# A change to a kernel

A Trainium2 kernel in Tile. Each change is traced through the code before it is run; then its result is given, and at the end why.

## The inputs

From the reference program:

~~~python
D_MODEL = 1024
BATCH = 1
SEQ = 2048
DEPTH = 1
D_MIX = D_MODEL
D_ATTN = D_MIX // 2
HEAD_DIM = 64
N_HEADS = D_ATTN // HEAD_DIM
N_KV_HEADS = 2
Q_PER_KV = N_HEADS // N_KV_HEADS
D_KV = N_KV_HEADS * HEAD_DIM
WINDOW = 128
BLOCK = 128
D_SSM = D_MIX - D_ATTN
SSM_GROUP = 16
N_SSM_GROUPS = D_SSM // SSM_GROUP
STATE = 64
D_IN = D_ATTN + 2 * D_KV + D_SSM
N_EXPERTS = 32
TOP_K = 4
D_FF = D_MODEL
SWIGLU_LIMIT = 7.0
SWIGLU_ALPHA = 1.702
EPS = 1e-6
NEG_INF = -1e30
kernel_name = "hybrid_swa_s5_moe_adaln_block"
~~~

The reference program's inputs, by name, type and shape:

~~~text
x: float32 [1, 2048, 1024]
c: float32 [1, 1024]
w_ada: float32 [1, 1024, 6144]
b_ada: float32 [1, 6144]
norm_mix: float32 [1, 1024]
w_in: float32 [1, 1024, 1280]
b_in: float32 [1, 1280]
q_norm: float32 [1, 64]
k_norm: float32 [1, 64]
sinks: float32 [1, 8]
lam_re: float32 [1, 32, 64]
lam_im: float32 [1, 32, 64]
log_dt: float32 [1, 32]
b_re: float32 [1, 32, 64, 16]
b_im: float32 [1, 32, 64, 16]
c_re: float32 [1, 32, 16, 64]
c_im: float32 [1, 32, 16, 64]
d_skip: float32 [1, 512]
w_glu: float32 [1, 512, 512]
b_glu: float32 [1, 512]
attn_out_norm: float32 [1, 512]
ssm_out_norm: float32 [1, 512]
w_out: float32 [1, 1024, 1024]
norm_ffn: float32 [1, 1024]
w_router: float32 [1, 1024, 32]
b_router: float32 [1, 32]
w_gate_up: float32 [1, 32, 1024, 2048]
b_gate_up: float32 [1, 32, 2048]
w_down: float32 [1, 32, 1024, 1024]
b_down: float32 [1, 32, 1024]
~~~

## The kernel

This version passes the check below. Parts that the changes do not touch are left out, as marked.

~~~python
import math
from contextlib import ExitStack
import numpy as np
import concourse.bass as bass
import concourse.tile as tile
from concourse import mybir
from concourse.bass import ds
from concourse._compat import with_exitstack
F32 = mybir.dt.float32
F16 = mybir.dt.float16
I32 = mybir.dt.int32
U32 = mybir.dt.uint32
# ... lines 13 to 16 left out
T = 2048
D = 1024
NT = T // 128
KD = D // 128
HQ, HKV, DH = 8, 2, 64
DQ, DKV, DU = 512, 128, 512
DIN = DQ + 2 * DKV + DU
# ... lines 24 to 74 left out
        if st in pos:
# ... lines 76 to 78 left out
        if st in pos:
# ... lines 80 to 129 left out
            p = ps.tile([128, 8, 128], F16, name="py")
# ... lines 131 to 236 left out
            py = pyL if last else [ps.tile([128, 512], F32, name="py" if t % 2 == 0 else ("pg", "pu")[h]) for h in range(2)]
# ... lines 238 to 336 left out
def hybrid_block_kernel(ctx: ExitStack, tc: tile.TileContext, a, out, dbg=None, stop=None):
# ... lines 338 to 340 left out
    at_d = nc.dram_tensor("attn_scratch", [T, 2 * DQ], F16, kind="Internal").ap()
# ... lines 342 to 357 left out
def mixer(mix: ExitStack, tc, ctx, a, out, u_d, at_d, h2s, tbl, bgd, id16, g2b, mask, rows, ex, dbg, stop):
# ... lines 359 to 364 left out
    def flat(t):
        n = len(t.shape)
        return t if n == 2 else t.rearrange("p a b -> p (a b)") if n == 3 else t.rearrange("p a b c -> p (a b c)")
# ... lines 368 to 378 left out
    def newton(pool, m, tag, fill=()):
        n = m.shape[1]
        v, y, t = (pool.tile([128, n], F32, name=tag + s) for s in "vyt")
        def other():
            if fill:
                fill.pop(0)()
        V.tensor_scalar(v, m, EPS, None, op0=OP.add)
        other()
        V.tensor_scalar(t.bitcast(I32), v.bitcast(I32), 1, None, op0=OP.logical_shift_right)
        V.tensor_scalar(v, v, -0.5, None, op0=OP.mult)
        V.tensor_scalar(y.bitcast(I32), t.bitcast(I32), -1.0, float(0x5F3759DF), op0=OP.mult, op1=OP.add)
        other()
        for _ in range(3):
            if n == 1:
                V.scalar_tensor_tensor(t, y, v, y, op0=OP.mult, op1=OP.mult)
            else:
                V.tensor_tensor(t, y, y, op=OP.mult)
                other()
                V.tensor_tensor(t, t, v, op=OP.mult)
            other()
            V.scalar_tensor_tensor(y, t, 1.5, y, op0=OP.add, op1=OP.mult)
            other()
        return y
# ... lines 402 to 428 left out
    gkb, gq, snk = TTf[:, 3840:3840 + DH], TTf[:, 3904:3904 + DH], TTf[:, 3968:3968 + HQ]
    aw = aph.enter_context(tc.tile_pool(name="aw", bufs=1))
    sc = aw.tile([128, D], F16, name="sc")
# ... lines 432 to 437 left out
    st = [dict() for _ in range(NT)]
    def load_x(i):
        if i < NT:
# ... lines 441 to 455 left out
    def small_loads():
# ... lines 457 to 465 left out
        for dst, src, n in ((gq, a["q_norm"], DH), (gkb, a["k_norm"], DH), (snk, a["sinks"], HQ)):
# ... lines 467 to 782 left out
    def transpose_x(i):
        st[i]["xT"] = []
        for q_, src in enumerate((xh, xl)):
# ... lines 786 to 788 left out
            d = aw.tile([128, KD, 128], F16, name=f"xT{q_}", bufs=2)
            (A.activation(flat(d), p, AF.Copy) if q_ == 0 else V.tensor_copy(flat(d), p))
# ... lines 791 to 799 left out
    m0 = aw.tile([128, 2], F32, name="m0")
# ... lines 801 to 808 left out
    for n, _ in enumerate(af):
# ... lines 810 to 817 left out
        if n == 6:
            rs0 = newton(aw, m0, "n0")
# ... lines 820 to 834 left out
    V.scalar_tensor_tensor(gkb, gkb, 1.0 / math.sqrt(DH), gq, op0=OP.mult, op1=OP.mult)
    prep.close()
    ap_ = aph.enter_context(tc.tile_pool(name="ap", bufs=1, side="right", reuse_waits="tile"))
    def new_ms():
        return aw.tile([128, 12], F32, name="ms", bufs=2)
# ... lines 840 to 849 left out
    def proj_q(i):
        p = proj(i, 0, 512)
        st[i]["qk"] = qk = ap_.tile([128, 10, DH], F32, name="qk")
        V.scalar_tensor_tensor(qk[:, 0:8].rearrange("p h d -> p (h d)"), p, 1 / SW, biasb[:, 0:512], op0=OP.mult, op1=OP.add)
    def proj_kv(i, ms):
# ... lines 855 to 857 left out
        sq = ap_.tile([128, 10, DH], F32, name="sq")
        A.activation(sq, qk, AF.Square, scale=1 / 8.0)
        vt = ap_.tile([128, DKV], F32, name="vt")
        V.scalar_tensor_tensor(vt, p[:, 128:256], 1 / SW, biasb[:, 640:768], op0=OP.mult, op1=OP.add)
        st[i]["vh"], st[i]["vl"] = ap_.tile([128, DKV], F16, name="vh", bufs=4), ap_.tile([128, DKV], F16, name="vl", bufs=4)
# ... lines 863 to 865 left out
    def proj_u(i):
        p = proj(i, 768, 1280)
        ut = ap_.tile([128, DU], F32, name="ut")
        V.scalar_tensor_tensor(ut, p, 1 / SW, biasb[:, 768:1280], op0=OP.mult, op1=OP.add)
        nc.sync.dma_start(u_d[i * 128:(i + 1) * 128, :], ut)
    def norm_qk(i, r10):
        qk = st[i]["qk"]
        V.tensor_tensor(qk, qk, r10[:, :, None].to_broadcast([128, 10, DH]), op=OP.mult)
        G.tensor_tensor(qk[:, 8:10], qk[:, 8:10], gkb[:, None, :].to_broadcast([128, 2, DH]), op=OP.mult)
        st[i]["qs"] = qs = ap_.tile([128, HQ, 2, DH], F16, name="qs")
        A.activation(qs[:, :, 0], qk[:, 0:8], AF.Copy)
        st[i]["ks"] = ks = ap_.tile([128, HKV, 2, 2, DH], F16, name="ks")
        for kv in range(HKV):
            kb = qk[:, 8 + kv, None, :].to_broadcast([128, 2, DH])
            G.tensor_copy(ks[:, kv, 0], kb)
            G.tensor_tensor(ks[:, kv, 1], kb, ks[:, kv, 0], op=OP.subtract)
    def split_q(i):
        qk, qs = st[i]["qk"], st[i]["qs"]
        V.tensor_tensor(qs[:, :, 1], qk[:, 0:8], qs[:, :, 0], op=OP.subtract)
    def transpose_qk(i, eng=None):
        qs, ks = st[i]["qs"], st[i]["ks"]
        pq = bank(F16)
        for h in range(HQ):
            PE.transpose(pq[:, h * 128:h * 128 + 128], qs[:, h].rearrange("p a d -> p (a d)"), id16)
        st[i]["qT"] = qT = ap_.tile([128, HQ, 128], F16, name="qT")
        (V.tensor_copy(flat(qT), pq) if eng else A.activation(flat(qT), pq, AF.Copy))
        pk = bank(F16)
        for kv in range(HKV):
            for q_ in range(2):
                PE.transpose(pk[:, (kv * 2 + q_) * 128:(kv * 2 + q_) * 128 + 128], ks[:, kv, q_].rearrange("p a d -> p (a d)"), id16)
        st[i]["kT"] = kT = ap_.tile([128, HKV, 2, 128], F16, name="kT", bufs=3)
        V.tensor_copy(flat(kT), pk[:, :512])
    def blocks(i):
        return (i - 1, i) if i else (i,)
    def scores(i):
        w_ = 128 * len(blocks(i))
        st[i]["S"] = S_ = ap_.tile([128, HQ, 256], F32, name="S")
        st[i]["mx"] = mx = aw.tile([128, HQ], F32, name="mx")
        mk = (mask if w_ == 256 else mask[:, 1:2]).rearrange("p b k -> p (b k)")
        st[i]["max"] = []
        for hh in range(HQ // 2):
            p = bank()
            for h2 in range(2):
                h = hh * 2 + h2
                for bi, b in enumerate(blocks(i)):
                    for q_ in range(2):
                        PE.matmul(p[:, h2 * 256 + bi * 128:h2 * 256 + bi * 128 + 128], st[i]["qT"][:, h], st[b]["kT"][:, h // 4, q_],
                                  start=q_ == 0, stop=q_ == 1)
            for h2 in range(2):
                h = hh * 2 + h2
                st[i]["max"].append(lambda h=h, p=p, o=h2 * 256: V.tensor_tensor_reduce(
                    out=S_[:, h, :w_], in0=p[:, o:o + w_], in1=mk, scale=1.0, scalar=snk[:, h:h + 1],
                    op0=OP.add, op1=OP.max, accum_out=mx[:, h:h + 1]))
    def softmax_max(i):
        nb = aw.tile([128, HQ], F32, name="nb")
        V.tensor_scalar(nb, st[i]["mx"], -1.0, LN, op0=OP.mult, op1=OP.add)
        es = aw.tile([128, HQ], F32, name="es")
        V.tensor_tensor(es, snk, nb, op=OP.add)
        st[i]["sm"] = nb, aw.tile([128, HQ], F32, name="den", bufs=2), es
    def softmax_exp(i):
        w_ = 128 * len(blocks(i))
        S_ = st[i]["S"]
        nb, den, es = st[i]["sm"]
        for h in range(HQ):
            A.activation(S_[:, h, :w_], S_[:, h, :w_], AF.Exp, bias=nb[:, h:h + 1], accum_out=den[:, h:h + 1])
        A.activation(es, es, AF.Exp)
    def softmax_hi(i):
        w_ = 128 * len(blocks(i))
        st[i]["p"] = ph, pl = ap_.tile([128, HQ, 256], F16, name="ph"), ap_.tile([128, HQ, 256], F16, name="pl")
        A.activation(ph[:, :, :w_], st[i]["S"][:, :, :w_], AF.Copy)
    def softmax_end(i):
        w_ = 128 * len(blocks(i))
        nb, den, es = st[i]["sm"]
        ph, pl = st[i]["p"]
        V.tensor_tensor(den, den, es, op=OP.add)
        V.reciprocal(den, den)
        V.tensor_tensor(pl[:, :, :w_], st[i]["S"][:, :, :w_], ph[:, :, :w_], op=OP.subtract)
        st[i]["den"] = den
    def transpose_p(i):
        st[i]["PT"] = {}
        for bi in range(len(blocks(i))):
            for q_, src in enumerate(st[i]["p"]):
                p = bank(F16)
                for h in range(HQ):
                    PE.transpose(p[:, h * 128:h * 128 + 128], src[:, h, bi * 128:bi * 128 + 128], id16)
                d = ap_.tile([128, HQ, 128], F16, name=f"PT{bi}{q_}")
                (A.activation(flat(d), p, AF.Copy) if q_ == 0 else V.tensor_copy(flat(d), p))
                st[i]["PT"][bi, q_] = d
    def pv(i):
        po = bank()
        nb_ = len(blocks(i))
        for h in range(HQ):
            n = 0
            for bi, b in enumerate(blocks(i)):
                for pq_, vq in PASS:
                    PE.matmul(po[:, h * 64:h * 64 + 64], st[i]["PT"][bi, pq_][:, h],
                              st[b]["vl" if vq else "vh"][:, (h // 4) * 64:(h // 4) * 64 + 64], start=n == 0, stop=n == nb_ * 3 - 1)
                    n += 1
        st[i]["po"] = po
    def pv_end(i, ms):
        po = st[i]["po"]
        st[i]["o"] = o = ap_.tile([128, 10, DH], F32, name="qk")[:, :HQ] if i == NT - 1 else ap_.tile([128, HQ, DH], F32, name="o")
        V.tensor_tensor(o, po.rearrange("p (h d) -> p h d", h=HQ), st[i]["den"][:, :, None].to_broadcast([128, HQ, DH]), op=OP.mult)
        A.activation(sc[:, :512], o.rearrange("p h d -> p (h d)"), AF.Square, scale=1 / math.sqrt(DQ), accum_out=ms)
        if "attn" in dbg:
# ... lines 971 to 977 stand in the diff
    def ada_second():
        def load(n):
            c, k0 = n // 4, n % 4 * 2
            w = g2b.rearrange("p (k d) -> p k d", k=2)
            nc.sync.dma_start(w, a["w_ada"][0, k0 * 128:k0 * 128 + 256, 2 * D + c * 512:2 * D + c * 512 + 512]
                              .rearrange("(k p) d -> p k d", p=128))
            return w
        w = load(0)
        yield
        for c in range(8):
            acc = ap_.tile([128, 512], F32, name="acc")
            for k in range(KD):
                if k == 0:
                    V.tensor_scalar(acc, w[:, 0], cs[:, 0:1], None, op0=OP.mult)
                else:
                    V.scalar_tensor_tensor(acc, w[:, k % 2], cs[:, k:k + 1], acc, op0=OP.mult, op1=OP.add)
                if k % 2 and 4 * c + k // 2 < 31:
                    w = load(4 * c + k // 2 + 1)
                    yield
            pend.append((c, acc))
            yield
            while pend:
                yield
            V.tensor_tensor(mod2[:, c * 4:c * 4 + 4], mcol[0][:, 0:4], cols[:, 48 + c * 4:52 + c * 4], op=OP.add)
            if c == 5:
                V.scalar_tensor_tensor(mod2[:, 16:24], mod2[:, 16:24], 1.0, cols[:, 16:24], op0=OP.add, op1=OP.mult)
            yield
    pend, mcol = [], [None]
    def mod_columns():
        if pend:
            c, acc = pend.pop()
            mcol[0] = pm = bank()
            for b in range(4):
                PE.matmul(pm[:, b:b + 1], acc[:, b * 128:(b + 1) * 128], ones32[:, 0:1], start=True, stop=True)
    NB = 4
    NS_ = 2 * NP // NB
    us = x4[:3]
    def y_load(hf):
        nc.sync.dma_start(yb[hf], u_d[hf * HALF:(hf + 1) * HALF, :].rearrange("(c t) d -> c t d", t=LC))
    def toeplitz():
        dv = x4[2][:, :512].rearrange("p (g h) -> p g h", h=GH)
        kt = Kt.rearrange("q p j h -> q (p j) h")
        G.tensor_tensor(dv, id32[:, None, 112:].to_broadcast([128, NG, GH]), Dc[:, :, None].to_broadcast([128, NG, GH]), op=OP.mult)
        G.tensor_tensor(kt, kt, dv, op=OP.add)
        shi, sh = x4[2][:, 512:864], xl.bitcast(F32)[:, :352]
        G.iota(shi.bitcast(I32), pattern=[[1, 352]], base=-112, channel_multiplier=-1)
        V.tensor_scalar(sh, shi.bitcast(I32), 0.0, None, op0=OP.is_equal)
        for t in range(LC):
            d = 7 - t
            px = bank()
            PE.matmul(px, sh[:, 112 + 16 * d:240 + 16 * d], Kt.rearrange("q p j h -> q (p j h)"), start=True, stop=True)
            dst, src = TT[:, :, :, t, :].rearrange("q p j h -> q (p j) h"), px.rearrange("q (g h) -> q g h", h=GH)
            (A.activation(dst, src, AF.Copy) if t % 2 else V.tensor_copy(dst, src))
            yield
    sb = [dict() for _ in range(NS_)]
    def s_load(n):
        hf, b = divmod(n, NP // NB)
        ur = x4[3].rearrange("p (g t h) -> p g t h", g=8, t=LC)
        A.activation(ur, yb[hf][:, :, b * 8 * GH:(b + 1) * 8 * GH].rearrange("p t (g h) -> p g t h", h=GH), AF.Copy)
    def s_turn(n):
        sb[n]["U"] = U = us[n % 4].rearrange("p (a j c) -> p a j c", a=NB, j=2)
        ur = x4[3].rearrange("p (g t h) -> p g t h", g=8, t=LC)
        for i2 in range(2):
            p = bank()
            for i in range(4):
                PE.transpose(p[:, i * 128:i * 128 + 128], ur[:, i2 * 4 + i].rearrange("p t h -> p (t h)"), id32)
            A.activation(U[:, i2 * 2:i2 * 2 + 2].rearrange("p a j c -> p (a j c)"), p, AF.Copy)
    ad = ada_second()
    for _ in range(8):
        next(tables)
    ms = new_ms()
    G.memset(ms, 1.0)
    square_x(2, ms[:, 10:11])
    have = lambda j: 0 <= j < NT
    def more():
        next(ad, None)
        next(tables, None)
    for i in range(NT):
        nms = new_ms()
        if i < 2 or i > NT - 5:
            G.memset(nms, 1.0)
        proj_q(i)
        if i and have(i + 1):
            split_x(i + 1)
        if have(i + 3):
            square_x(i + 3, nms[:, 10:11])
        if have(i - 1):
            transpose_qk(i - 1)
        mod_columns()
        if have(i - 3):
            pv(i - 3)
        if have(i - 2):
            softmax_end(i - 2)
        if have(i - 3):
            pv_end(i - 3, ms[:, 11:12])
        more()
        proj_kv(i, ms)
        if i and have(i + 1):
            transpose_x(i + 1)
        mxs = []
        if have(i - 1):
            scores(i - 1)
            mxs = st[i - 1]["max"]
            mxs.pop(0)()
        V.tensor_reduce(ms[:, 0:10], st[i]["sq"], axis=AX.X, op=OP.add)
        first = mxs[:4]
        y = newton(aw, ms, "nw", first)
        run(f() for f in first)
        if have(i + 2):
            gain_x(i + 2, y[:, 10:11])
            shift_x(i + 2, G)
        norm_qk(i, y[:, 0:10])
        if i >= 7:
            next(ad, None)
        run(f() for f in mxs[4:5])
        next(tables, None)
        split_q(i)
        run(f() for f in mxs[5:])
        if have(i - 1):
            softmax_max(i - 1)
        more()
        proj_u(i)
        if have(i - 2):
            transpose_p(i - 2)
        if have(i - 3):
            store_o(i - 3, y[:, 11:12])
        if have(i - 1):
            softmax_exp(i - 1)
        if have(i - 1):
            softmax_hi(i - 1)
        load_x(i + 4)
        if i == NT - 1:
            y_load(0)
        more()
        ms = nms
    tp_ = toeplitz()
    def shift(n):
        for _ in range(n):
            next(tp_, None)
    mod_columns()
    transpose_qk(15, V)
    pv(13)
# ... lines 1120 to 1153 stand in the diff
    if stop == "A":
        return
    op_ = outw.enter_context(tc.tile_pool(name="outw", bufs=1, reuse_waits="tile"))
    woh = [op_.tile([128, KD, D], F16, name=f"wo{q_}") for q_ in range(2)]
    bgl = op_.tile([128, DU], F32, name="bgl")
    sw = tabs.enter_context(tc.tile_pool(name="sw", bufs=2, side="right", reuse_waits="tile"))
    us.append(sw.tile([128, D], F32, name="u3", bufs=1))
    carry = [sw.tile([128, NP], F32, name=f"carry{q_}", bufs=1) for q_ in range(2)]
    bcast_load(bgl, a["b_glu"], DU, nc.sync)
    def mod_row(dst, i, h, new):
        dg = new()
        for b in range(4):
            V.tensor_scalar(dg[:, b * 128:b * 128 + 128], id32, mod2[:, i * 8 + h * 4 + b:i * 8 + h * 4 + b + 1], None, op0=OP.mult)
        yield
        pz = bank()
        PE.matmul(pz, ones32, dg[:, :512], start=True, stop=True)
        A.activation(dst[:, h * 512:h * 512 + 512], pz, AF.Copy)
    g1b = sw.tile([128, D], F32, name="g1b", bufs=1)
    bgu = xl.bitcast(F32).rearrange("p (e j q) -> p e j q", j=8, q=2)
    gcs = sw.tile([128, KD], F32, name="gcs", bufs=1)
    V.tensor_scalar(gcs, cols[:, 24:32], SW, None, op0=OP.mult)
    def wst():
        return sw.tile([128, D], F32, name="wst", bufs=3)
    def out_weight(k):
        w = wst()
        nc.sync.dma_start(w, a["w_out"][0, k * 128:(k + 1) * 128, :])
        yield
        G.tensor_tensor(w, w, g1b, op=OP.mult)
        yield
        A.activation(woh[0][:, k], w, AF.Copy, scale=gcs[:, k:k + 1])
        yield
        V.scalar_tensor_tensor(woh[1][:, k], w, gcs[:, k:k + 1], woh[0][:, k], op0=OP.mult, op1=OP.subtract)
    def glu_weight(k):
        w = wst()
        nc.sync.dma_start(w[:, :DU], a["w_glu"][0, k * 128:(k + 1) * 128, :])
        yield
        A.activation(wgh[0][:, k], w[:, :DU], AF.Copy, scale=SW)
        yield
        V.scalar_tensor_tensor(wgh[1][:, k], w[:, :DU], SW, wgh[0][:, k], op0=OP.mult, op1=OP.subtract)
    def expert_bias(h):
        b32 = wst()
        nc.sync.dma_start(b32[:E, :], a["b_gate_up"][0][:, h * D:(h + 1) * D])
        yield
        for q_ in range(2):
            p = bank()
            for j in range(4):
                PE.transpose(p[:, j * E:(j + 1) * E], b32[:E, j * 256 + q_:j * 256 + q_ + 255:2], id32[:E, :E])
            V.tensor_scalar(bgu[:, :, h * 4:h * 4 + 4, q_].rearrange("p e j -> p j e"), p[:, :4 * E].rearrange("p (j e) -> p j e", j=4),
                            float(q_), SW, op0=OP.add, op1=OP.mult)
    def empty_table():
        yield
        te = wst().bitcast(I32).rearrange("p (s c) -> p s c", c=2)
        G.memset(te[:, :, 0], T)
        G.memset(te[:, :, 1], 0)
        nc.sync.dma_start(tbl.rearrange("(p s) c -> p s c", p=128), te)
    def weights():
        g1, g2 = ([mod_row(d, i, h, wst) for h in range(2)] for d, i in ((g1b, 0), (g2b, 3)))
        o, gl, eb = [out_weight(k) for k in range(KD)], [glu_weight(k) for k in range(4)], [expert_bias(h) for h in range(2)]
        queue = [*g1, o[0], gl[0], o[1], gl[1], o[2], gl[2], o[3], gl[3], o[4], g2[0], o[5], g2[1], o[6], eb[0], o[7], eb[1], empty_table()]
        active = []
        while queue or active:
            for it in list(active):
                if next(it, 0) == 0:
                    active.remove(it)
            if queue:
                active.append(queue.pop(0))
                next(active[-1])
            yield
        nc.sync.dma_start(bgd.rearrange("e p c -> p e c"), bgu.rearrange("p e j q -> p e (j q)"))
    wts = weights()
    def s_in(n):
        b = n % (NP // NB)
        U = sb[n]["U"]
        pv_ = [bank(), bank()]
        for r in range(2):
            for i in range(NB):
                for j in range(2):
                    PE.matmul(pv_[r][j * 64:j * 64 + 64, i * 128:i * 128 + 128], FT[:, b * NB + i, r, j * 64:j * 64 + 64],
                              U[:, i, j], start=True, stop=True)
        sh3 = [128, NB, NC]
# ... lines 1234 to 1287 left out
    for n in range(NS_ + 2):
# ... lines 1289 to 1292 left out
        if n + 2 < NS_:
            s_load(n + 2)
# ... lines 1295 to 1311 left out
    ow = mix.enter_context(tc.tile_pool(name="ow", side="right", reuse_waits="tile", bufs=2))
# ... lines 1313 to 1333 left out
    tok = oc.tile([128, NT], I32, name="tok")
# ... lines 1335 to 1355 left out
    def transpose_hl(src, n, name, eng, bufs=2):
# ... lines 1357 to 1370 left out
    ot = [dict() for _ in range(NT)]
    def o_load(i):
        hf, t = divmod(i, LC)
        ot[i]["at"] = at = ow.tile([128, 2, DQ], F16, name="at")
# ... lines 1375 to 1399 left out
    def glu(i, ms):
# ... lines 1401 to 1411 left out
        A.activation(g2, ot[i]["z"], AF.Square, scale=1 / math.sqrt(DU), accum_out=ms)
    def split_m(i, rz):
        ot[i]["ms"] = m = ow.tile([128, 2, DU], F16, name="ms")
# ... lines 1415 to 1421 left out
    def square_r(i, ms):
        A.activation(ot[i]["x"], ot[i]["x2"], AF.Square, scale=1 / 32.0, accum_out=ms)
# ... lines 1424 to 1447 left out
    rs_ = [dict() for _ in range(NT // RB)]
# ... lines 1449 to 1538 left out
    have = lambda j: 0 <= j < NT
# ... lines 1540 to 1545 left out
    for i in range(-1, NT):
        ms = new_oms()
        if not (have(i + 1) and have(i - 1)):
            G.memset(ms, 1.0)
        ge = gelu(i + 3) if have(i + 3) else none
        gl = glu(i + 1, ms[:, 0:1]) if have(i + 1) else none
# ... lines 1552 to 1556 left out
        if have(i):
            ot[i]["po"] = [bank(), bank()]
            out_half(i, 0, ot[i]["aT"])
            ot[i]["mT"] = transpose_hl(ot[i]["ms"], 4, "mT", "va")
        if have(i - 2):
            split_h(i - 2)
        if have(i - 1):
            square_r(i - 1, ms[:, 1:2])
# ... lines 1565 to 1580 left out
        if have(i + 1) or have(i - 1):
            y = newton(ow, ms, "no", [lambda: step(sr)])
# ... lines 1583 to 1597 left out
    a_, b_ = NT - 2, NT - 1
    sr = [start_rows(i, "xo", 3) for i in range(NT - 4, NT)]
    ms = new_oms()
    V.memset(ms, 1.0)
    choose(NT // RB - 2)
    gains(NT // RB - 2, V)
    square_r(b_, ms[:, 1:2])
    y = newton(ow, ms, "no")
# ... lines 1606 to 1608 left out
    place(NT // RB - 2)
    scatter(NT - 4)
    scatter(NT - 3)
# ... lines 1612 to 1619 left out
    choose(NT // RB - 1)
    place(NT // RB - 1)
    scatter(NT - 2)
    scatter(NT - 1)
    step(ex)
    step(ex)
    gains(NT // RB - 1, V)
# ... lines 1627 to 1685 left out
~~~

## The check

Each version is built for the chip and then run in the instruction-level simulator with its race detector on. The run must end, and the outputs must be finite and agree with the reference within bounds. A version can fail by a data race, a semaphore race, a deadlock, NaN or inf, wrong values, a read of memory that it has not written, or a refusal by the build. The simulator fills memory that was never written with NaN and refuses most reads of bytes that still belong to an earlier tile. Tile gives a tile its slot at its first write; tiles of one tag take their slots in the order in which the code first writes them, while other ready work may be reordered; a deadlock over slots is found when the kernel is built.

## Change 1, to the kernel above

~~~diff
--- before.py
+++ after.py
@@ -971,7 +971,8 @@
             nc.sync.dma_start(dbg["attn"][i * 128:(i + 1) * 128, :], o.rearrange("p h d -> p (h d)"))
     def store_o(i, ro):
         of = st[i]["o"].rearrange("p h d -> p (h d)")
-        ao = ap_.tile([128, 2, DQ], F16, name="ao")
+        ao = ap_.tile([128, HQ, 2, DH], F16, name="qs") if i == NT - 1 else ap_.tile([128, 2, DQ], F16, name="ao")
+        ao = flat(ao).rearrange("p (q d) -> p q d", q=2)
         A.activation(ao[:, 0], of, AF.Copy, scale=ro)
         V.scalar_tensor_tensor(ao[:, 1], of, ro, ao[:, 0], op0=OP.mult, op1=OP.subtract)
         nc.sync.dma_start(at_d[i * 128:(i + 1) * 128, :], ao.rearrange("p q d -> p (q d)"))
@@ -1120,34 +1121,31 @@
     run(ad)
     run(tables)
     pv_end(13, ms[:, 11:12])
+    softmax_end(14)
     shift(1)
     scores(15)
-    softmax_end(14)
-    y = newton(aw, ms, "nw", st[15]["max"])
     run(m() for m in st[15]["max"])
     softmax_max(15)
     y_load(1)
+    softmax_exp(15)
     transpose_p(14)
-    softmax_exp(15)
     softmax_hi(15)
     shift(2)
-    store_o(13, y[:, 11:12])
-    softmax_end(15)
+    store_o(13, newton(aw, ms[:, 11:12], "ny"))
+    s_load(0)
     pv(14)
     shift(2)
-    transpose_p(15)
-    s_load(0)
     ms = new_ms()
     pv_end(14, ms[:, 0:1])
-    shift(1)
+    store_o(14, newton(aw, ms[:, 0:1], "ny"))
+    softmax_end(15)
+    transpose_p(15)
+    pv(15)
+    shift(3)
+    pv_end(15, ms[:, 1:2])
     s_turn(0)
     s_load(1)
-    pv(15)
-    shift(2)
-    pv_end(15, ms[:, 1:2])
-    y = newton(aw, ms[:, 0:2], "ny")
-    store_o(14, y[:, 0:1])
-    store_o(15, y[:, 1:2])
+    store_o(15, newton(aw, ms[:, 1:2], "ny"))
     if "u" in dbg:
         nc.sync.dma_start(dbg["u"], u_d)
     aph.close()
~~~

### Trace

1. The diff, hunk by hunk.
- Hunk 1, `store_o`: for i = 15, `ao` becomes a tile of tag "qs" in `ap_`, shape [128, 8, 2, 64] F16. Other i keep tag "ao". Both are viewed as [128, 2, 512].
- Hunk 2, tail: `softmax_end(14)` moves before `scores(15)`. The "nw" newton is removed.
- `softmax_exp(15)` moves before `transpose_p(14)`.
- Three "ny" newtons of width 1 replace one "nw" and one width-2 "ny".
- `store_o(14)` moves before `pv_end(15)`. `s_load(0)` moves earlier.
- `softmax_end(15)` and `transpose_p(15)` move later, `pv(15)` ahead of `s_turn(0)`. `s_turn(0)` and `s_load(1)` follow `pv_end(15)`.
- Touched: tags S, ph, pl, den, PT, o, qk, qs, ao, ms, nyv/nyy/nyt, `x4[3]`, PSUM via `bank()`.

2. Hunk 1, shapes. `flat` of the 4-D tile gives 8·2·64 = 1024 F16 per partition, the same 2048 bytes as [128, 2, 512]. The split q=2 gives d = 512. The 3-D case flattens and splits back to its own shape. Both halves are written, `ao[:, 0]` by ScalarE and `ao[:, 1]` by VectorE, before the DMA reads them.

3. Hunk 1, slot. Tag "qs" has one slot. Is it free for the new tile? The last holder is `st[15]["qs"]`, whose last readers are the transposes in `transpose_qk(15, V)`, which stand before the diff. They need only `split_q(15)`, so the slot is released long before `store_o(15)`.

4. State on entry to the tail. Trip i = 15 ran `scores(14)`, `softmax_exp(14)`, `softmax_hi(14)`, `softmax_end(13)`, `transpose_p(13)`, `pv_end(12)`, `store_o(12)`. Then `pv(13)` runs. Live: S(14), ph(14), den(13) and den(14) in the two "den" slots; pl(14) is not yet written.

5. Tag S, one slot. S(14) is last read in `softmax_end(14)`: `V.tensor_tensor(pl..., st[i]["S"]..., ph...)`. S(15) is first written by the `max` lambdas. New order: `softmax_end(14)`, `scores(15)`, `run(m() for m in st[15]["max"])`. The reader precedes the new writer on VectorE. pl(14) needs pl(13) released by `transpose_p(13)`, done in the loop.

6. The removed "nw" newton. It computed y for all 12 columns and popped lambdas from `st[15]["max"]`. Now the list keeps all 8 lambdas and `run` executes each once, so `mx[:, 0..7]` is fully written before `softmax_max(15)`. They read four banks of `scores(15)`, with no `bank()` call in between. Only column 11 of y was used. `ms[:, 11:12]` is written by `accum_out=ms` in `pv_end(13, ...)`, and the new `newton(aw, ms[:, 11:12], "ny")` reads just that column.

7. The n == 1 path of `newton`: `V.scalar_tensor_tensor(t, y, v, y, op0=mult, op1=mult)`. This gives (y·v)·y with v = −0.5·(m+EPS), the same product as the two `tensor_tensor` lines. Then y = (t+1.5)·y. `v` is a [128, 1] F32 SBUF tile, a legal pointer scalar, and all inputs start at partition 0. `fill=()` is empty, so `other()` never pops. Whether an unprinted call already uses n == 1 cannot be seen.

8. Tags nyv, nyy, nyt. Three generations; the `aw` pool has bufs=1. y#1 is last read by `store_o(13)`, y#2 by `store_o(14)`, each before the next newton in program order. The argument newton is evaluated before the `store_o` body that reads it. No cycle arises.

9. Tag "den", two slots. den(15) is first written by `softmax_exp(15)` and needs den(13) released; its last reader is `pv_end(13)`, the first tail line. den(14) is finished by `softmax_end(14)` and read by `pv_end(14)`. den(15) is finished by `softmax_end(15)`, which still precedes `pv_end(15)`. `nb` and `es` of 14: `es` is last read in `softmax_end(14)`, ahead of `softmax_max(15)`.

10. Tags ph and pl, one slot each. ph(15) is written in `softmax_hi(15)`, which follows `transpose_p(14)`, the last reader of ph(14) and pl(14). pl(15) is written by `softmax_end(15)`, immediately before `transpose_p(15)` reads it. `softmax_exp(15)` touches S(15), den(15), es(15) only, so its move ahead of `transpose_p(14)` crosses nothing.

11. PT tags, one slot each. PT(14) needs `pv(13)` done, which is earlier. PT(15) needs `pv(14)` done; `transpose_p(15)` stands after it. `pv(15)` follows `transpose_p(15)`.

12. Tag "o", one slot. o(13) is read by `store_o(13)`, before `pv_end(14)` writes o(14). o(14) is read by `store_o(14)`. o(15) uses tag "qk", whose holder qk(15) was last read in `split_q(15)` and `norm_qk(15)`. ao(13) and ao(14) share one slot in sequence, separated by the DMA of 13.

13. Tag "ms", two slots. The loop-end `ms` holds one slot; the other held trip 15's tile, last read by that trip's newton. The new `ms = new_ms()` takes it. Column 0 is written by `pv_end(14, ms[:, 0:1])` and read by the second newton; column 1 by `pv_end(15, ms[:, 1:2])` and read by the third. No unwritten column is read.

14. `shift` count. Old: 1+2+2+1+2 = 8. New: 1+2+2+3 = 8. `toeplitz` yields LC times; `d = 7 - t` must stay at or above 0 and `s_load` has 1024 = 8·t·16, so LC = 8. All eight TT slices are written.

15. PSUM lifetime of `po`. `pv(14)`, two shift banks, `pv_end(14)`: the old code had two shift banks plus four from `transpose_p(15)` in that span. `pv(15)`, three shift banks, `pv_end(15)`: the old span had two. Could a ring of banks wrap onto po(15)? `bank()` is not printed. The printed loop holds four score banks pending at once, and the old po(14) outlived six later calls, so three is inside that. po(13) is unchanged.

16. `x4[3]` and `us[0]` = `x4[0]`. `s_load(0)` reads `yb[0]`, loaded by `y_load(0)` in trip 15, and writes `x4[3]`. `s_turn(0)` reads it, then `s_load(1)` rewrites it; that order is kept. `s_load(0)` now precedes `pv(14)`, `shift(2)` and `transpose_p(15)`. Those use PT, vh/vl, ph/pl, `xl`, Kt, TT, and `x4[2]` only in the first shift. None names `x4[3]`. The allocation of `yb`, `x4` and `tables` is left out; `run(tables)` has already ended by then.

17. The `sc` scratch is written by each `pv_end` on ScalarE and read by no moved line. Space shrinks slightly: "ny" tiles are now width 1, and no tag is new. Semaphores are all generated by Tile.

18. Weighing. Every single-slot tag has its last reader ahead of the next writer in program order, each statistic is written before its newton, and the generator count holds at 8. The riskiest new access is the reuse of tag "qs" for `ao` at i = 15, closed by `transpose_qk(15, V)` being the last reader and by the equal 2048 bytes. Next is the width-1 newton branch, closed by the algebra in step 7. The version is expected to pass.

Verdict before the run: it passes the check (chance of passing: 88 in 100).

### Result

The version passed the check.

## Why change 1 passed

A near version deadlocked:

~~~text
DeadlockException: Deadlock detected!
Tile S_6116 (needed by I-6154, InstCustomDveAnt from kernel.py::916) is waiting for a slot of tag 'S' (without tag= or offset=, a tile's tag is its name) of pool 'ap' (bufs=1); all of that tag's slots are held by S_5866.
If the tiles on a line above must be live at the same time, raise bufs= for their tag or give some of them another tag.
  line 1680, in kernel: with _tile.TileContext(nc) as tc:
~~~

From that version to this one:

~~~diff
--- before.py
+++ after.py
@@ -1122,4 +1122,5 @@
     run(tables)
     pv_end(13, ms[:, 11:12])
+    softmax_end(14)
     shift(1)
     scores(15)
@@ -1128,5 +1129,4 @@
     y_load(1)
     softmax_exp(15)
-    softmax_end(14)
     transpose_p(14)
     softmax_hi(15)
~~~

The tightest place is tag "S". `ap_.tile([128, HQ, 256], F32, name="S")` comes from pool `ap` with bufs=1, so there is one slot. The deciding rule comes from the code and the message: a tile gets its slot at its first write, and the holder keeps it until its last reader has run.

S(14) is last read in `softmax_end(14)`, by `V.tensor_tensor(pl[:, :, :w_], st[i]["S"][:, :, :w_], ph[:, :, :w_], op=OP.subtract)`. S(15) is first written by the `V.tensor_tensor_reduce` lambdas of `scores(15)`. This version keeps `softmax_end(14)` ahead of those lambdas.

The near version put it after `softmax_exp(15)`. The message shows S_6116, needed by I-6154, waiting for the slot held by S_5866; line 916 is the `V.tensor_tensor_reduce` lambda in `scores`, and only the place of `softmax_end(14)` differs, so these are S(15) and S(14). The message does not print the rest of the cycle. The code shows that the last reader of S(14) then stands behind the S(15) writers in VectorE's program order; why Tile did not move it ahead is not shown. Tile found this while building, so no program reached a chip.

In the kernel before the change, `softmax_end(14)` followed `scores(15)` but preceded the newton that popped the lambdas, and `scores` itself does not write S. The simulator pass settles nothing about the chip; not run there.

The trace in hindsight. Step 5 decided it: it placed the last reader of S(14) ahead of the first writer of S(15), the exact order whose loss deadlocked the near version.

Two small statements are off, and neither touches the verdict. Step 10 says `softmax_exp(15)` touches S(15), den(15) and es(15) only; it also reads nb(15) as `bias`. Step 17 says space shrinks, which is not shown: the "ny" tiles go from 8 to 4 bytes a partition, and Tile pads SBUF tiles.

Step 15 rested on the unprinted `bank()` and on what the old order tolerated. Step 16 rested on the left-out allocation of `yb`, `x4` and `tables`. Step 8 took bufs=1 for the "ny" tags from the printed `aw` pool. The pass settles, in the simulator only, the open doubts on po(15) across `shift(3)`, the earlier `s_load(0)`, the n == 1 branch of `newton` and the reuse of "qs". Step 18 ranked "qs" as riskiest; the near version points to tag "S".

To carry over. When pipeline stages are reordered in a Tile kernel's tail, list each bufs=1 tag and check that the old tile's last reader stands before the new tile's first write. The first write may be a deferred lambda rather than the function that calls `tile()`.
